# A change to a kernel

A Trainium2 kernel in raw Bass. Each change is traced through the code before it is run; then its result is given, and at the end why.

## The inputs

From the reference program:

~~~python
D_MODEL = 1024
BATCH = 1
SEQ = 512
DEPTH = 1
DEC_BATCH = 8
DEC_SEQ = 1
PAST_LEN = 2048
PAGE_SIZE = 128
M_HEADS = 4
M_HEAD_DIM = 128
M_WIDTH = M_HEADS * M_HEAD_DIM
M_CONV = 4
M_CHUNK = 64
A_HEADS = 8
A_KV_HEADS = 2
A_HEAD_DIM = 64
A_WIDTH = A_HEADS * A_HEAD_DIM
A_GROUP = A_HEADS // A_KV_HEADS
A_SCALE = A_HEAD_DIM ** -0.5
CMP_STRIDE = 16
CMP_BLOCK = 2 * CMP_STRIDE
CMP_HIDDEN = A_HEAD_DIM
SEL_BLOCK = 64
N_SEL = 16
WINDOW = 512
Q_BLOCK = 128
R_HEADS = 8
R_HEAD_DIM = 64
R_WIDTH = R_HEADS * R_HEAD_DIM
R_DECAY_RANK = 64
R_A_RANK = 64
R_GATE_RANK = 128
R_COLS = 3 * R_WIDTH + R_DECAY_RANK + R_A_RANK + R_GATE_RANK
LN_X_EPS = 64e-5
D_FF = ((-(-8 * D_MODEL // 3)) + 255) // 256 * 256
IN_SPLITS = (2 * M_WIDTH, M_WIDTH, M_WIDTH, 2 * M_HEADS,
             A_WIDTH, 6 * A_KV_HEADS * A_HEAD_DIM, 3 * A_HEADS,
             R_COLS, 3 * D_MODEL)
IN_COLS = sum(IN_SPLITS)
RMS_EPS = 1e-6
NEG = -1e30
FORCE = 1e9
~~~

The reference program's inputs, by name, type and shape:

~~~text
x_prompt: float32 [1, 512, 1024]
x_sample: float32 [8, 1, 1024]
cache_cmp_k: float32 [1, 160, 128, 2, 64]
cache_cmp_v: float32 [1, 160, 128, 2, 64]
cache_slc_k: float32 [1, 160, 128, 2, 64]
cache_slc_v: float32 [1, 160, 128, 2, 64]
cache_win_k: float32 [1, 8, 512, 2, 64]
cache_win_v: float32 [1, 8, 512, 2, 64]
state_mlstm_conv: float32 [1, 8, 3, 1024]
state_mlstm_C: float32 [1, 8, 4, 128, 128]
state_mlstm_n: float32 [1, 8, 4, 128]
state_mlstm_m: float32 [1, 8, 4]
state_rwkv_shift: float32 [1, 8, 1, 1792]
state_rwkv: float32 [1, 8, 8, 64, 64]
page_table: int32 [8, 16]
norm1_g: float32 [1, 1024]
w_in: float32 [1, 1024, 8224]
mlstm_if_bias: float32 [1, 2, 4]
mlstm_conv_w: float32 [1, 4, 1024]
mlstm_conv_b: float32 [1, 1024]
nsa_cmp_pe: float32 [1, 2, 32, 64]
nsa_cmp_w1: float32 [1, 2, 2048, 64]
nsa_cmp_w2: float32 [1, 2, 64, 64]
rwkv_mu: float32 [1, 1792]
rwkv_w0: float32 [1, 512]
rwkv_w2: float32 [1, 64, 512]
rwkv_a0: float32 [1, 512]
rwkv_a2: float32 [1, 64, 512]
rwkv_g2: float32 [1, 128, 512]
rwkv_k_k: float32 [1, 512]
rwkv_k_a: float32 [1, 512]
rwkv_r_k: float32 [1, 8, 64]
rwkv_ln_g: float32 [1, 512]
rwkv_ln_b: float32 [1, 512]
w_branch_m: float32 [1, 512, 1024]
w_branch_a: float32 [1, 512, 1024]
w_branch_r: float32 [1, 512, 1024]
w_out: float32 [1, 1024, 1024]
norm2_g: float32 [1, 1024]
w_gate_up: float32 [1, 1024, 5632]
w_down: float32 [1, 2816, 1024]
final_norm_g: float32 [1024]
~~~

## The kernel

This version passes the check below. Parts that the changes do not touch are left out, as marked.

~~~python
from contextlib import ExitStack
import concourse.bass as bass
from concourse import mybir
import numpy as np
F32 = mybir.dt.float32
I32 = mybir.dt.int32
ALU = mybir.AluOpType
ACT = mybir.ActivationFunctionType
AX = mybir.AxisListType
D, T, NS = 1024, 512, 8
TOK = T + NS
HALF = TOK // 2
KT = D // 128
MH, MD = 4, 128
NPAGE, PAGE = 16, 128
# ... lines 16 to 62 left out
    at, cols, out = 0, {}, []
# ... lines 64 to 68 left out
def block_selector():
    e = np.zeros((128, NPAGE, 2, 64))
# ... lines 71 to 80 left out
class Counts:
# ... lines 82 to 96 left out
    def moved(self, name, *index, lane=""):
        return self._add(f"moved_{name}{lane}", (name, *index), 16)
# ... lines 99 to 103 left out
    def at(self, *name):
        key, value = self.known[name] if self.known else ("pe_steps", 1)
        return self.sem(key), value
def v3(ap, a):
    return ap.rearrange("p (a n) -> p a n", a=a)
def build(nc, io, known, phases):
    ctx = ExitStack()
    with ctx:
        counts = Counts(nc, ctx, known)
        sem, step, tile_done, moved, so_far, at = (counts.sem, counts.step, counts.tile_done, counts.moved,
                                                   counts.so_far, counts.at)
# ... lines 115 to 121 left out
        gate_rows = nc.dram_tensor("gate_rows", (24, 128, TOK), F32).ap()
# ... lines 123 to 125 left out
        ring = sb("ring", RING * 1024)
# ... lines 127 to 200 left out
        def spill_act(act, i, bank):
            if i:
                act.wait_ge(*at("gate_out", i - 1))
            nc.scalar.activation(halves(gst[:, :]), pair(bank), ACT.Sigmoid).then_inc(*step("act", "g_sig", i))
            act.wait_ge(*so_far("act"))
            act.dma_start(gate_rows[i], gst[:, :]).then_inc(*moved("gate_out", i))
# ... lines 207 to 1111 left out
        UNITS = [(qt, g, br) for qt in range(4) for g in range(2) for br in range(2)]
        KB = [(i, kb) for i, (qt, g, br) in enumerate(UNITS) for kb in range(qt + 1)]
# ... lines 1114 to 1162 left out
        def gates_in(p, i):
            if i >= 2:
                p.wait_ge(*at("b_merged", i - 2))
            p.wait_ge(*at("gate_out", GATE_ORDER.index(BRANCHES[i])))
            p.dma_start(GIN[i % 2], gate_rows[GATE_ORDER.index(BRANCHES[i])]).then_inc(*moved("gate_in", i, lane=i % 2))
        XP = Pb[0].rearrange("p j n -> p (j n)").rearrange("p (kv j l n) -> p kv j l n", kv=2, j=2, l=16)
        HBANK = (3, 4, 6, 7)
        class Attn:
            def pe(pe):
# ... lines 1172 to 1177 left out
                for i, br in enumerate((3, 5)):
                    for st in range(4):
                        ins = nc.tensor.transpose(PS[:, i, st * 128:(st + 1) * 128], KV[:, br, st * 128:(st + 1) * 128], id128)
# ... lines 1181 to 1222 left out
                def scores(i):
                    qt, g, br = UNITS[i]
# ... lines 1225 to 1228 left out
                    for j in range(4):
                        ins = nc.tensor.matmul(PS[:, j, 0:W], Q[q, j, qt * 128:W], KV[q, (2, 4)[br], 0:W], start=True, stop=True)
                    ins.then_inc(*step("pe", "sc_ps", i))
                scores(0)
                for i, (qt, g, br) in enumerate(UNITS):
                    if g == 0 and br == 0:
# ... lines 1235 to 1241 left out
                    if br == 0:
# ... lines 1243 to 1246 left out
                    for kb in range(qt + 1):
# ... lines 1248 to 1253 left out
                        ins = nc.tensor.matmul(PS[:, o, :], VR2[:, br, kb, :], PTb[n % 2], start=False, stop=br == 1 and kb == qt)
                        ins.then_inc(*step("pe", "pv", n))
                pe.wait_ge(*so_far("pe"))
            def act(act):
# ... lines 1258 to 1268 left out
                for i, (qt, g, br) in enumerate(UNITS):
                    if g == 0 and br == 0:
# ... lines 1271 to 1290 left out
                    if br == 1:
# ... lines 1292 to 1295 left out
            def dve(v):
# ... lines 1297 to 1317 left out
                def cmp(qt):
# ... lines 1319 to 1359 left out
                for i, (qt, g, br) in enumerate(UNITS):
                    if g == 0 and br == 0:
                        cmp(qt)
# ... lines 1363 to 1367 left out
                    h = 8 * (br + 1) + 4 * g
# ... lines 1369 to 1378 left out
                            v.wait_ge(*at("pt_ps", n))
                            if n >= 2:
                                v.wait_ge(*at("pv", n - 2))
                            nc.vector.tensor_copy(PTb[n % 2], PS[:, 4, :]).then_inc(*step("dve", "pt", n))
                        stall_dve(v, stall_kb(i, kb))
            def pool(p):
                p.dma_start(w1d.rearrange("p kv j l h -> p (kv j l h)"), io["w1d"]).then_inc(*moved("w1d"))
                p.dma_start(w1.rearrange("p kv l j h -> p (kv l j h)"), io["w1"]).then_inc(*moved("w1"))
                p.dma_start(ped, io["pe"]).then_inc(*moved("ped"))
                p.dma_start(w2, io["w2"]).then_inc(*moved("w2"))
                p.wait_ge(*at("a_evac", 9))
                p.dma_start(io["o_kv"], KVr).then_inc(*moved("kv_out"))
                p.wait_ge(*at("table"))
                key_pages(p, 0, 1)
                for i in range(2):
                    gates_in(p, i)
                for b in range(NS):
                    p.dma_start(io["o_winp"][b], io["win"][:, b, :, 1:512].rearrange("p k n -> k p n")).then_inc(*moved("win_out"))
                for i in range(2, 16):
                    gates_in(p, i)
                p.wait_ge(*at("win_out"))
                p.wait_ge(*at("kv_out"))
        a = KEEP
        NSLOT = 23
        WIN = [Qr[:, i * 512:(i + 1) * 512] for i in range(2)]
        HIDS = take(512)
        HID, HSGs = HIDS[:, 0:256], HIDS[:, 256:512]
        KCs = take(128)
        QD = take(NS * 8).rearrange("p (b h) -> p b h", b=NS)
        SC_ = take(NSLOT * 64).rearrange("p (s n) -> p s n", s=NSLOT)
        VCs = take(NS * 128).rearrange("p (b f) -> p b f", b=NS)
        MXs, SMs = take(192), take(192)
        MXT = take(1)
        DGm = take(192)
        GBs = take(192)
        spent = w1d.rearrange("p kv j l h -> p (kv j l h)")
        ONEW = spent[:, 2048:4096].rearrange("p (k b f) -> p k b f", k=2, b=NS)
        BSEL = spent[:, 0:2048].rearrange("p (g n) -> p g n", g=NPAGE)
        OH = spent[:, 0:1024]
        PGRP = take(16)
        RANK, RSEL = take(NBLK), take(NBLK)
        TOP8 = take(8)
        ADDT = take(16)
        ADD = take(256).rearrange("p (g n) -> p g n", g=NPAGE)
        G24D = take(192)
        VPw = [ap.rearrange("p (g f) -> p g f", g=4) for ap in (
            Qr[:, 1024:1536], Qr[:, 1536:2048], KVr[:, 0:512], KVr[:, 512:1024], SGe[:, 0:512], HIDS, *WIN)]
        base = TOP - 4680 - KT * TOK - TOK - 128 - 2 * NPAGE * 384
        assert a <= base and base + NPAGE * 384 >= attn_end
        PG = [region(base + x * NPAGE * 384, NPAGE * 384).rearrange("p (g k n) -> p g k n", g=NPAGE, k=3) for x in (1, 0)]
        tab = region(TOP - 4680 - KT * TOK - TOK - 128, 128).bitcast(I32)
        VP = [PG[i // 3].rearrange("p g k n -> p (g k n)")[:, i % 3 * 2048:(i % 3 + 1) * 2048].rearrange("p (g f) -> p g f", g=NPAGE)
              for i in range(6)] + [xn[:, i * 2048:(i + 1) * 2048].rearrange("p (g f) -> p g f", g=NPAGE) for i in range(2)]
        VORDER = (6, 7, 0, 1, 2, 3, 4, 5)
        LAST_GATE = max(f for f, (kind, _) in enumerate(FILL_ITEMS) if kind == "gate")
        assert a <= TOP - 4680, a
        SLOTS = {"sel": (0, 17), "win": (17, 22), "cmp": (22, 23)}
        def page(queue, b, pg):
            n_pool = io["pages"].shape[0]
            return bass.ds(queue.value_load(tab[0:1, b * NPAGE + pg:b * NPAGE + pg + 1], min_val=0, max_val=n_pool - 1), 1)
        def key_pages(queue, b, lane):
            if b >= 2:
                queue.wait_ge(*at("s_sc_ps", b - 2))
                queue.wait_ge(*at("s_hid_ps", b - 2))
            for pg in range(lane, NPAGE, 2):
                queue.dma_start(PG[b % 2][:, pg], io["pages"][page(queue, b, pg)].rearrange("a p k n -> p (a k) n")).then_inc(
                    *moved("pages", b, lane, lane=2 * lane + b % 2))
        def value_pages(queue, b, lane):
            if b < 6:
# ... lines 1448 to 1454 stand in the diff
        class Sample:
            def pe(pe):
                pe.wait_ge(*at("g24d"))
                ins = nc.tensor.matmul(PS[:, 7, 0:192], C("ones")[0:24, :], G24D[0:24, :], start=True, stop=True)
                ins.then_inc(*step("pe", "gb_ps"))
                for i, kv in enumerate((3, 5)):
                    for b in range(NS):
                        ins = nc.tensor.transpose(PS[0:1, 3 + 2 * i + b // 4, b % 4 * 128:b % 4 * 128 + 128], KV[:, kv, T + b:T + b + 1], id128)
                ins.then_inc(*step("pe", "new_v_ps"))
                pe.wait_ge(*at("new_v"))
                pe.wait_ge(*at("gb"))
                pe.wait_ge(*at("qd"))
                for b in range(NS + 2):
                    if b < NS:
                        p_ = PG[b % 2]
                        for lane in range(2):
                            pe.wait_ge(*at("pages", b, lane))
                        if b >= 1:
                            pe.wait_ge(*at("s_x", b - 1))
                        for kv in range(2):
                            for l in range(8):
                                ins = nc.tensor.matmul(PS[:, kv, 0:256], w1[:, kv, l, :, :].rearrange("p j h -> p (j h)"),
                                                       p_[:, :, kv, l * 16:(l + 1) * 16], start=l == 0, stop=l == 7)
                        ins.then_inc(*step("pe", "s_hid_ps", b))
                    if b >= 2:
                        c = b - 2
                        pe.wait_ge(*at("s_kvc", c))
                        if c >= 1:
                            pe.wait_ge(*at("s_cmp_scores", c - 1))
                        ins = nc.tensor.matmul(PS[0:127, 6, 0:8], KCs[:, 0:127], QD[:, c, :], start=True, stop=True)
                        ins.then_inc(*step("pe", "s_cmp_ps", c))
                    if 1 <= b <= NS:
                        c = b - 1
                        pe.wait_ge(*at("s_x", c))
                        if c >= 1:
                            pe.wait_ge(*at("s_hid_parts", c - 1))
                        for kv in range(2):
                            for g in range(2):
                                for j in range(2):
                                    n = g * 128 + j
                                    ins = nc.tensor.matmul(PS[64 * g:64 * g + 64, 7, kv * 128:kv * 128 + 127], id128[:, 64 * j:64 * j + 64],
                                                           HALVES[c % 2][kv][:, n:n + 127], start=j == 0, stop=j == 1)
                        ins.then_inc(*step("pe", "s_hc_ps", c))
                    if b < NS:
                        if b >= 1:
                            pe.wait_ge(*at("s_scores", b - 1))
                        for pg in range(NPAGE):
                            ins = nc.tensor.matmul(PS[:, 2, pg * 8:pg * 8 + 8], p_[:, pg, 2, :], QD[:, b, :], start=True, stop=True)
                        nc.tensor.matmul(PS[0:1, 2, 128:136], KV[:, 2, T + b:T + b + 1], QD[:, b, :], start=True, stop=True)
                        pe.wait_ge(*at("win", b))
                        for i in range(4):
                            nc.tensor.matmul(PS[:, 2, 136 + i * 8:144 + i * 8], WIN[b % 2][:, i * 128:(i + 1) * 128], QD[:, b, :], start=True, stop=True)
                        ins = nc.tensor.matmul(PS[0:1, 2, 168:176], KV[:, 4, T + b:T + b + 1], QD[:, b, :], start=True, stop=True)
                        ins.then_inc(*step("pe", "s_sc_ps", b))
                    if 1 <= b <= NS:
                        c = b - 1
                        pe.wait_ge(*at("s_hid", c))
                        if c >= 1:
                            pe.wait_ge(*at("s_kvc", c - 1))
                        for g in range(2):
                            q = slice(64 * g, 64 * g + 64)
                            nc.tensor.matmul(PS[q, 3, 0:127], w2[q, 0:64], HID[q, 0:127], start=True, stop=True)
                        for g in range(2):
                            q = slice(64 * g, 64 * g + 64)
                            ins = nc.tensor.matmul(PS[0:127, 4 + g, 0:64], HID[q, 128:255], w2[q, 64:128], start=True, stop=True)
                        ins.then_inc(*step("pe", "s_kvc_ps", c))
                def softmax(br):
                    pe.wait_ge(*at("s_max", br))
                    ins = nc.tensor.transpose(PS[0:64, 0, 0:128], MXs[:, 0:64], id128)
                    ins.then_inc(*step("pe", "s_maxt_ps", br))
                    pe.wait_ge(*at("s_maxd", br))
                    ins = nc.tensor.matmul(PS[:, 1, 0:64], C("ones")[0:64, :], DGm[0:64, 0:64], start=True, stop=True)
                    ins.then_inc(*step("pe", "s_maxb_ps", br))
                    pe.wait_ge(*at("s_sum", br))
                    ins = nc.tensor.matmul(PS[:, 2, 0:64], C("ones"), SMs[:, 0:64], start=True, stop=True)
                    ins.then_inc(*step("pe", "s_sum_ps", br))
                pe.wait_ge(*at("s_cmp_scores", NS - 1))
                softmax("cmp")
                pe.wait_ge(*at("pgrp"))
                ins = nc.tensor.matmul(PS[0:16, 3, 0:NBLK], PGRP, C("covers"), start=True, stop=True)
                ins.then_inc(*step("pe", "rank_ps"))
                pe.wait_ge(*at("rsel"))
                ins = nc.tensor.transpose(PS[0:32, 4, 0:16], RSEL[0:16, 0:32], id128[0:16, 0:16])
                ins.then_inc(*step("pe", "addt_ps"))
                pe.wait_ge(*at("addt"))
                pe.wait_ge(*at("blocksel"))
                for pg in range(NPAGE):
                    ins = nc.tensor.matmul(PS[:, 3, pg * 16:pg * 16 + 16], BSEL[0:32, pg, :], ADDT[0:32, :], start=True, stop=True)
                ins.then_inc(*step("pe", "add_ps"))
                softmax("sel")
# ... lines 1545 to 1554 stand in the diff
                        nc.tensor.matmul(out[pg % 4], SC_[:, pg, o], VP[b][:, pg, :], start=pg < 4, stop=False, tile_position=(0, 32 * (pg % 4)))
                    for i in range(4):
                        nc.tensor.matmul(out[i], SC_[:, 17 + i, o], VPw[b][:, i, :], start=False, stop=i == 3, tile_position=(0, 32 * i))
                    nc.tensor.matmul(out[0], SC_[0:1, 16, o], ONEW[0:1, 0, b, :], start=False, stop=True, tile_position=(0, 0))
                    nc.tensor.matmul(out[1], SC_[0:1, 21, o], ONEW[0:1, 1, b, :], start=False, stop=True, tile_position=(0, 32))
                    ins = nc.tensor.matmul(out[2], SC_[0:127, 22, o], VCs[0:127, b, :], start=False, stop=True, tile_position=(0, 64))
                    ins.then_inc(*step("pe", "s_pv", b))
                for x in range(2):
                    pe.wait_ge(*at("s_o", x))
                    for b in range(4 * x, 4 * x + 4):
                        ins = nc.tensor.matmul(PS[:, 5, b * 8:b * 8 + 8], OH[:, b * 128:b * 128 + 128],
                                               C("fold")[:, b % 4 * 8:b % 4 * 8 + 8], start=True, stop=True)
                ins.then_inc(*step("pe", "s_o_ps"))
                pe.wait_ge(*so_far("pe"))
            def act(act):
                for b in range(NS + 1):
                    if b < NS:
                        act.wait_ge(*at("s_hid_ps", b))
                        if b >= 2:
                            act.wait_ge(*at("s_hc_ps", b - 2))
                        for kv in range(2):
                            nc.scalar.copy(HALVES[b % 2][kv].rearrange("p (g s n) -> p g s n", g=2, s=NPAGE),
                                           PS[:, kv, 0:256].rearrange("p (s g n) -> p g s n", g=2, s=NPAGE)).then_inc(*step("act", "s_x", b))
                    if b >= 1:
                        act.wait_ge(*at("s_hc_ps", b - 1))
                        if b >= 2:
                            act.wait_ge(*at("s_kvc_ps", b - 2))
                        for kv in range(2):
                            src = PS[:, 7, kv * 128:kv * 128 + 127]
                            nc.scalar.activation(HID[:, kv * 128:kv * 128 + 127], src, ACT.Identity, bias=PEB[:, kv:kv + 1]).then_inc(*step("act"))
                            nc.scalar.activation(HSGs[:, kv * 128:kv * 128 + 127], src, ACT.Sigmoid, bias=PEB[:, kv:kv + 1]).then_inc(*step("act", "s_hid_parts", b - 1))
                for br in ("cmp", "sel", "win"):
# ... lines 1587 to 1597 stand in the diff
                nc.vector.tensor_tensor(G24D[0:24, :].rearrange("p (r b h) -> p r b h", r=3, b=NS),
                                               g24[0:24, T:TOK].unsqueeze(1).unsqueeze(3).broadcast_to([24, 3, NS, 8]),
                                               id128[0:24, 0:24].rearrange("p (r h) -> p r h", r=3).unsqueeze(2).broadcast_to([24, 3, NS, 8]),
                                               ALU.mult).then_inc(*step("dve", "g24d"))
                nc.vector.memset(QD, 0.0).then_inc(*step("dve"))
                v.wait_ge(*so_far("dve"))
                for g in range(2):
                    q = slice(64 * g, 64 * g + 64)
                    nc.vector.tensor_copy(QD[q, :, 4 * g:4 * g + 4], Q[q, :, T:TOK].rearrange("p j b -> p b j")).then_inc(*step("dve", "qd"))
                v.wait_ge(*at("gb_ps"))
                nc.vector.tensor_copy(GBs, PS[:, 7, 0:192]).then_inc(*step("dve", "gb"))
                v.wait_ge(*at("new_v_ps"))
                nc.vector.tensor_copy(ONEW[0:1].rearrange("p k b f -> p (k b f)").rearrange("p (a n) -> p a n", a=4), PS[0:1, 3:7, :]).then_inc(*step("dve", "new_v"))
                for b in range(NS + 2):
                    if b >= 2:
                        c = b - 2
                        v.wait_ge(*at("s_cmp_ps", c))
                        nc.vector.tensor_scalar(SC_[0:127, 22, c * 8:c * 8 + 8], PS[0:127, 6, 0:8], SCALE, None, ALU.mult).then_inc(*step("dve", "s_cmp_scores", c))
                    if b < NS:
                        o = slice(b * 8, b * 8 + 8)
                        v.wait_ge(*at("s_sc_ps", b))
                        nc.vector.tensor_scalar(SC_[:, 0:16, o], PS[:, 2, 0:128].rearrange("p (s h) -> p s h", s=16), SCALE, None, ALU.mult).then_inc(*step("dve"))
                        nc.vector.tensor_scalar(SC_[0:1, 16, o], PS[0:1, 2, 128:136], SCALE, None, ALU.mult).then_inc(*step("dve"))
                        nc.vector.tensor_scalar(SC_[:, 17:21, o], PS[:, 2, 136:168].rearrange("p (s h) -> p s h", s=4), SCALE, None, ALU.mult).then_inc(*step("dve"))
                        nc.vector.tensor_scalar(SC_[0:1, 21, o], PS[0:1, 2, 168:176], SCALE, None, ALU.mult).then_inc(*step("dve", "s_scores", b))
                    if 1 <= b <= NS:
                        c = b - 1
                        v.wait_ge(*at("s_hid_parts", c))
                        nc.vector.tensor_tensor(v3(HID, 2)[:, :, 0:127], v3(HID, 2)[:, :, 0:127], v3(HSGs, 2)[:, :, 0:127], ALU.mult).then_inc(*step("dve", "s_hid", c))
                        v.wait_ge(*so_far("dve"))
                        v.wait_ge(*at("s_kvc_ps", c))
                        nc.vector.tensor_copy(KCs[:, 0:127], PS[:, 3, 0:127]).then_inc(*step("dve"))
                        nc.vector.tensor_copy(v3(VCs[0:127, c, :], 2), PS[0:127, 4:6, 0:64]).then_inc(*step("dve", "s_kvc", c))
                v.wait_ge(*so_far("dve"))
                nc.vector.tensor_scalar(SC_[:, 17, :], SC_[:, 17, :], C("first"), None, ALU.add).then_inc(*step("dve"))
                v.wait_ge(*so_far("dve"))
                def softmax(br, gate):
                    a_, b_ = SLOTS[br]
                    n = b_ - a_
                    S = SC_[:, a_:b_, :]
                    nc.vector.tensor_reduce(MXs[:, 0:64], S.rearrange("p s n -> p n s"), AX.X, ALU.max).then_inc(*step("dve", "s_max", br))
                    v.wait_ge(*so_far("dve"))
                    v.wait_ge(*at("s_maxt_ps", br))
                    nc.vector.tensor_reduce(MXT[0:64, :], PS[0:64, 0, 0:128], AX.X, ALU.max).then_inc(*step("dve"))
                    v.wait_ge(*so_far("dve"))
                    nc.vector.tensor_scalar(DGm[0:64, 0:64], id128[0:64, 0:64], MXT[0:64, :], None, ALU.mult).then_inc(*step("dve", "s_maxd", br))
                    v.wait_ge(*so_far("dve"))
                    v.wait_ge(*at("s_maxb_ps", br))
                    nc.vector.tensor_tensor(S, S, PS[:, 1, 0:64].unsqueeze(1).broadcast_to([128, n, 64]), ALU.subtract).then_inc(*step("dve", "s_sub", br))
                    v.wait_ge(*so_far("dve"))
                    v.wait_ge(*at("s_exp", br))
                    nc.vector.tensor_reduce(SMs[:, 0:64], S.rearrange("p s n -> p n s"), AX.X, ALU.add).then_inc(*step("dve", "s_sum", br))
                    v.wait_ge(*so_far("dve"))
                    v.wait_ge(*at("s_sum_ps", br))
                    nc.vector.reciprocal(SMs[:, 64:128], PS[:, 2, 0:64]).then_inc(*step("dve"))
                    v.wait_ge(*so_far("dve"))
                    if br == "cmp":
                        nc.vector.tensor_tensor(MXs[:, 64:128], SC_[:, 22, :], SMs[:, 64:128], ALU.mult).then_inc(*step("dve"))
                        v.wait_ge(*so_far("dve"))
                        nc.vector.tensor_reduce(PGRP, MXs[:, 64:128].rearrange("p (g j) -> p g j", j=4), AX.X, ALU.add).then_inc(*step("dve", "pgrp"))
                        v.wait_ge(*so_far("dve"))
                    nc.vector.tensor_tensor(SMs[:, 64:128], SMs[:, 64:128], GBs[:, gate * 64:(gate + 1) * 64], ALU.mult).then_inc(*step("dve"))
                    v.wait_ge(*so_far("dve"))
                    nc.vector.tensor_tensor(S, S, SMs[:, 64:128].unsqueeze(1).broadcast_to([128, n, 64]), ALU.mult).then_inc(*step("dve", "s_p"))
                    v.wait_ge(*so_far("dve"))
                softmax("cmp", 0)
                r = slice(0, 16)
                v.wait_ge(*at("rank_ps"))
                nc.vector.tensor_copy(RANK[r, :], PS[r, 3, 0:NBLK]).then_inc(*step("dve"))
                v.wait_ge(*so_far("dve"))
                nc.vector.memset(RANK[r, 0:1], 1e9).then_inc(*step("dve"))
                v.wait_ge(*so_far("dve"))
                nc.vector.memset(RANK[r, NBLK - 2:NBLK], 1e9).then_inc(*step("dve"))
                v.wait_ge(*so_far("dve"))
                for _ in range(2):
                    nc.vector.max(TOP8[r, :], RANK[r, :]).then_inc(*step("dve"))
                    v.wait_ge(*so_far("dve"))
                    nc.vector.match_replace(RSEL[r, :], TOP8[r, :], RANK[r, :], -3e38).then_inc(*step("dve"))
                    v.wait_ge(*so_far("dve"))
                    nc.vector.tensor_copy(RANK[r, :], RSEL[r, :]).then_inc(*step("dve"))
                    v.wait_ge(*so_far("dve"))
                nc.vector.tensor_scalar(RSEL[r, :], RANK[r, :], -1e37, NEG, ALU.is_gt, ALU.mult).then_inc(*step("dve", "rsel"))
                v.wait_ge(*so_far("dve"))
                v.wait_ge(*at("addt_ps"))
                nc.vector.tensor_copy(ADDT[0:32, :], PS[0:32, 4, 0:16]).then_inc(*step("dve", "addt"))
                v.wait_ge(*so_far("dve"))
                v.wait_ge(*at("add_ps"))
                nc.vector.tensor_copy(ADD, PS[:, 3, 0:256].rearrange("p (g n) -> p g n", g=NPAGE)).then_inc(*step("dve"))
                v.wait_ge(*so_far("dve"))
                S4 = SC_[:, 0:16, :].rearrange("p s (g j) -> p s g j", j=4)
                for j in range(4):
                    nc.vector.tensor_tensor(S4[:, :, :, j], S4[:, :, :, j], ADD, ALU.add).then_inc(*step("dve"))
                v.wait_ge(*so_far("dve"))
# ... lines 1691 to 1697 stand in the diff
                for g in range(2):
                    q = slice(64 * g, 64 * g + 64)
                    nc.vector.tensor_copy(YA[q, :, T:TOK], O[q, :, 4 * g:4 * g + 4].rearrange("p b j -> p j b")).then_inc(*step("dve", "ya"))
            def pool(p):
                p.dma_start(BSEL[0:32].rearrange("p g n -> p (g n)"), io["blocksel"]).then_inc(*moved("blocksel"))
                p.wait_ge(*at("qd"))
                for b in range(NS):
                    if b >= 1:
                        key_pages(p, b, 1)
                    if b >= 2:
                        p.wait_ge(*at("s_sc_ps", b - 2))
                    p.dma_start(WIN[b % 2], io["win"][:, b, 0, :]).then_inc(*moved("win", b, lane=b % 2))
                for b in VORDER:
                    value_pages(p, b, 1)
        a = 0
        a = KT * TOK
        SG = [take(TOK) for _ in range(2)]
        PR = [take(TOK) for _ in range(2)]
        X2r = take(KT * TOK)
        X2 = tiles(X2r, KT)
        SQ2 = take(KT * TOK)
        assert a < TOP - 4680
        GA_IN = tiles(region(14560, KT * TOK), KT)
        class Merge:
            def pe(pe):
                for m in range(8):
                    if m >= 4:
                        pe.wait_ge(*at("gated", m - 4))
                    product(pe, start["merge"] + m, m % 4, YA, kts=4)
                for m in range(8):
                    if m == 0:
                        pe.wait_ge(*at("merged"))
                    if m >= 4:
                        pe.wait_ge(*at("x2", m - 4))
                    product(pe, start["out"] + m, m % 4, MG)
                pe.wait_ge(*so_far("pe"))
            def act(act):
                squares_act(act, "norm2", X2, SQ2t, range(KT), "x2")
            def dve(v):
                for m in range(8):
                    v.wait_ge(*at("gate_a_in", m))
                    v.wait_ge(*at("tile", start["merge"] + m))
                    nc.vector.tensor_tensor(halves(PR[m % 2]), pair(m % 4), halves(GA_IN[:, m, :]), ALU.mult).then_inc(*step("dve", "gated", m))
                    v.wait_ge(*so_far("dve"))
                    nc.vector.tensor_tensor(MG[:, m, :], MG[:, m, :], PR[m % 2], ALU.add).then_inc(*step("dve", "merged"))
                v.wait_ge(*so_far("dve"))
                v.wait_ge(*at("x_again"))
                for m in range(8):
                    v.wait_ge(*at("tile", start["out"] + m))
                    nc.vector.tensor_tensor(halves(X2[:, m, :]), pair(m % 4), halves(X2[:, m, :]), ALU.add).then_inc(*step("dve", "x2", m))
                    if m:
                        add_square(v, "norm2", SQ2t, m - 1)
# ... lines 1750 to 1755 stand in the diff
        UNITS_F = ([("up", i) for i in range(12)] + [("down", p) for p in range(4)]
                   + [("up", i) for i in range(12, FT)] + [("down", 4 + p) for p in range(4)])
        DOWN_K = (6, 5)
        LASTN = len(UNITS_F) - 1
        XT = SQ2.rearrange("p (s k n) -> p s k n", s=4, k=4)
        HB = region(14560, 7 * 6 * HALF).rearrange("p (s j n) -> p s j n", s=7, j=6)
        UPW = [region(25480, 2048), ring[:, 0:2048], ring[:, 2048:4096]]
        SUMW = [region(33220 + 2304 * x, 2304) for x in range(2)]
        E1 = [region(x * HALF, HALF) for x in range(2)]
        U2, U3 = region(2 * HALF, HALF), region(3 * HALF, HALF)
        GTF = [region(2080 + x * 1040, TOK) for x in range(2)]
        SGF = [region(2080 + x * 1040 + TOK, TOK) for x in range(2)]
        DWN = [region(27528 + 768 * x, 768) for x in range(7)] + [region(4160, 768)]
        def blocks(n):
            kind, i = UNITS_F[n]
            if kind == "up":
                raw = [UPW[i % 3][:, x * 512:(x + 1) * 512] for x in range(4)]
                own = [SUMW[n % 2][:, x * 512:(x + 1) * 512] for x in range(4)]
            else:
                w = DOWN_K[i // 4] * 128
                a11, a12, a21, a22 = (DWN[4 * (i % 2) + x][:, 0:w] for x in range(4))
                raw = [a11, a12, a21, a22]
                own = [SUMW[n % 2][:, x * 768:x * 768 + w] for x in range(2)] + [a21, SUMW[n % 2][:, 1536:1536 + w]]
            return raw, own
        def factors(n):
            kind, i = UNITS_F[n]
            (a11, a12, a21, a22), (s1, s2, s3, s4) = blocks(n)
            if kind == "up":
                b11, b21, b22 = XN[:, 0:4, 0:HALF], XN[:, 4:8, 0:HALF], XN[:, 4:8, HALF:TOK]
                t1, t2, t3, t4 = (XT[:, x] for x in range(4))
            else:
                k = DOWN_K[i // 4]
                b11, t3, b21, b22, t1, t2, t4 = (HB[:, x, 0:k] for x in range(7))
            return {1: (a11, b11), 2: (a12, b21), 3: (s4, b22), 4: (a22, t4), 5: (s1, t1), 6: (s2, t2), 7: (s3, t3)}
        def weight_sums(v, n):
            kind, i = UNITS_F[n]
            v.wait_ge(*at("ffn_w", n))
            if n >= 2:
                v.wait_ge(*at("f3", n - 2))
                v.wait_ge(*at("f7", n - 2))
            (a11, a12, a21, a22), (s1, s2, s3, s4) = blocks(n)
            nc.vector.tensor_tensor(s1, a21, a22, ALU.add).then_inc(*step("dve", "f_s1", n))
            v.wait_ge(*so_far("dve"))
            nc.vector.tensor_tensor(s2, s1, a11, ALU.subtract).then_inc(*step("dve", "f_s2", n))
            nc.vector.tensor_tensor(s3, a11, a21, ALU.subtract).then_inc(*step("dve", "f_s3", n))
            v.wait_ge(*so_far("dve"))
            nc.vector.tensor_tensor(s4, a12, s2, ALU.subtract).then_inc(*step("dve", "f_s4", n))
        ORDER_F = (1, 5, 2, 6, 3, 7, 4)
        def bank_f(n, x):
            return (7 * n + ORDER_F.index(x)) % 8
        def product_ps(n, x):
            return PS[:, bank_f(n, x), 0:HALF]
        class Ffn:
            def pe(pe):
                norm_pe(pe, "norm2", SQ2t)
                for n, (kind, i) in enumerate(UNITS_F):
                    of = factors(n)
                    kts = 4 if kind == "up" else DOWN_K[i // 4]
                    def quad(x):
                        q = 7 * n + ORDER_F.index(x) - 8
                        if q >= 0:
                            pe.wait_ge(*at("f_out", q // 7, ORDER_F[q % 7]))
                        w, src = of[x]
                        for k in range(kts):
                            if n == 0 and x == 1:
                                pe.wait_ge(*at("norm2", "out", k))
                            ins = nc.tensor.matmul(product_ps(n, x), w[:, k * 128:(k + 1) * 128], src[:, k, :],
                                                   start=k == 0, stop=k == kts - 1)
# ... lines 1824 to 1916 left out
                        v.wait_ge(*so_far("dve"))
                        b11, b12, b21, b22, t1, t2, t4 = (HB[:, x, j, :] for x in range(7))
                        if not odd:
                            nc.vector.tensor_tensor(t1, b12, b11, ALU.subtract).then_inc(*step("dve", "ht", i, 1))
                        else:
                            nc.vector.tensor_tensor(t2, b22, t1, ALU.subtract).then_inc(*step("dve"))
                            nc.vector.tensor_tensor(b12, b22, b12, ALU.subtract).then_inc(*step("dve"))
                            v.wait_ge(*so_far("dve"))
                            nc.vector.tensor_tensor(t4, b21, t2, ALU.subtract).then_inc(*step("dve", "ht", i, 4))
                    else:
                        m = 2 * (i % 4)
                        x11, x12, x21, x22 = (X2[:, m + a_, b_ * HALF:(b_ + 1) * HALF] for a_ in range(2) for b_ in range(2))
                        nc.vector.tensor_tensor(x11, x11, e1, ALU.add).then_inc(*step("dve"))
                        v.wait_ge(*so_far("dve"))
                        nc.vector.tensor_tensor(x11, product_ps(n, 2), x11, ALU.add).then_inc(*step("dve", "f_out", n, 2))
                        nc.vector.tensor_tensor(x12, product_ps(n, 5), x12, ALU.add).then_inc(*step("dve"))
                        nc.vector.tensor_tensor(x22, product_ps(n, 5), x22, ALU.add).then_inc(*step("dve", "f_out", n, 5))
                        v.wait_ge(*at("f6", n))
                        nc.vector.tensor_tensor(U2, product_ps(n, 6), e1, ALU.add).then_inc(*step("dve", "f_out", n, 6))
                        v.wait_ge(*so_far("dve"))
                        nc.vector.tensor_tensor(x12, x12, U2, ALU.add).then_inc(*step("dve"))
                        v.wait_ge(*so_far("dve"))
                        v.wait_ge(*at("f3", n))
                        nc.vector.tensor_tensor(x12, product_ps(n, 3), x12, ALU.add).then_inc(*step("dve", "f_out", n, 3))
                        if i >= 4:
                            counts.name_last("dve", "x3", m)
                        v.wait_ge(*at("f7", n))
                        nc.vector.tensor_tensor(U3, product_ps(n, 7), U2, ALU.add).then_inc(*step("dve", "f_out", n, 7))
                        v.wait_ge(*so_far("dve"))
                        nc.vector.tensor_tensor(x22, x22, U3, ALU.add).then_inc(*step("dve"))
                        nc.vector.tensor_tensor(x21, x21, U3, ALU.add).then_inc(*step("dve"))
                        v.wait_ge(*so_far("dve"))
                        v.wait_ge(*at("f4", n))
                        nc.vector.tensor_tensor(x21, product_ps(n, 4), x21, ALU.add).then_inc(*step("dve", "f_out", n, 4))
                        counts.name_last("dve", "f_done", n)
                        if i >= 4:
                            counts.name_last("dve", "x3", m + 1)
                            for t in range(m - 1, m + 1):
                                if t >= 0:
                                    add_square(v, "normf", SQ2t, t)
                add_square(v, "normf", SQ2t, KT - 1)
                norm_dve(v, "normf", X2, XN, "gf")
            def pool(p):
                for k in range(0, KT, 2):
                    p.wait_ge(*at("normf", "out", k + 1))
                    o = slice(k * TOK, (k + 2) * TOK)
                    p.dma_start(io["o_y"][:, o], xn[:, o]).then_inc(*moved("y_out"))
                p.wait_ge(*at("y_out"))
        table = {"norm1": Norm1, "rwkv": Rwkv, "mlstm": Mlstm, "attn": Attn, "sample": Sample, "merge": Merge, "ffn": Ffn}
        order = [table[n] for n in phases]
        block = ctx.enter_context(nc.Block())
        def run(eng, name, programs):
            for i, program in enumerate(programs):
                program(eng)
                meet(eng, name, i)
        @block.sync
        def _(sp):
            def sample_pages():
                sp.wait_ge(sem("phase_left"), 3 * 4)
                sp.dma_start(tab[0:1, :], io["table"]).then_inc(*moved("table"))
                sp.wait_ge(*at("table"))
                for b in range(NS):
                    key_pages(sp, b, 0)
                    if b == 0:
                        for g in range(start["fill"], start["merge"]):
                            weights_in(g)
                        sp.wait_ge(sem("phase_left"), 4 * 4)
                for b in VORDER[0:2]:
# ... lines 1985 to 1995 stand in the diff
                    sp.wait_ge(sem("tile_done"), g - RING + 1)
                n = PIECES[g] * 128
                sp.dma_start(ring[:, g % RING * 1024:g % RING * 1024 + n], io["w"][g, :, 0:n]).then_inc(
                    *moved("weights", g, lane=g % RING))
            sp.wait_ge(*at("x"))
            for g in range(start["fill"]):
                weights_in(g)
            sample_pages()
            for g in range(start["merge"] + RING, len(PIECES)):
                weights_in(g)
            for n, (kind, i) in enumerate(UNITS_F):
                if n == 1:
                    sp.wait_ge(sem("tile_done"), len(PIECES))
                if kind == "up":
                    if i >= 3:
                        sp.wait_ge(*at("f4", n - 3 if i < 12 or i >= 15 else n - 7))
                    for x in range(2):
                        sp.dma_start(UPW[i % 3][:, x * 1024:(x + 1) * 1024], io["w_up"][2 * i + x]).then_inc(*moved("ffn_w", n, lane=i % 3))
                else:
                    if i >= 2:
                        sp.wait_ge(*at("f4", n - 2 if i % 4 >= 2 else n - 12))
                    w = DOWN_K[i // 4] * 128
                    for x in (0, 2, 3, 1):
                        sp.dma_start(DWN[4 * (i % 2) + x][:, 0:w], io["w_down"][4 * i + x, :, 0:w]).then_inc(*moved("ffn_w", n, lane=3 + i % 2))
        @block.tensor
        def _(eng):
            run(eng, "pe", [phase.pe for phase in order])
        @block.scalar
        def _(eng):
            run(eng, "act", [phase.act for phase in order])
        @block.vector
        def _(eng):
            run(eng, "dve", [phase.dve for phase in order])
        @block.gpsimd
        def _(eng):
            run(eng, "pool", [phase.pool for phase in order])
        return counts.found
OUTS = {"o_y": (128, KT * TOK), "o_kv": (128, 6 * TOK), "o_winp": (NS, 2, 128, 511),
        "o_conv": (128, 8 * 3 * (1 + NS)), "o_pC": (128, MH * 128), "o_pn": (128, MH), "o_pm": (4, 1),
        "o_sC": (128, NS * MH * 128), "o_sn": (128, MH * NS), "o_sm": (4, NS),
        "o_shift": (128, 14 * (1 + NS)), "o_pS": (128, 256), "o_sS": (128, 2048)}
def pack(i):
    f = np.float32
    A = {k: np.asarray(v) for k, v in i.items()}
    def per_feature(v):
        v = v.reshape(-1, v.shape[-1] // 128, 128)
        return v.transpose(2, 1, 0).reshape(128, -1)
    w_in = A["w_in"][0]
    sizes = (1024, 512, 512, 8, 512, 768, 24, 1792, 3072)
    at = np.concatenate([[0], np.cumsum(sizes)])
    m_qk, m_v, m_o, m_if, a_q, a_kv, a_g, r_c, mer = (w_in[:, at[n]:at[n + 1]] for n in range(9))
    small = np.zeros((D, 128), f)
    small[:, 0:24], small[:, 32:36], small[:, 64:68] = a_g, m_if[:, 0:4], m_if[:, 4:8]
    q = a_q.reshape(D, 2, 4, 64).transpose(0, 2, 1, 3).reshape(D, 512)
    tiles = []
    def add(w):
        k, n = w.shape[0] // 128, w.shape[1] // 128
        t = np.zeros((n, 128, 8, 128), f)
        t[:, :, 0:k] = w.reshape(k, 128, n, 128).transpose(2, 1, 0, 3)
        tiles.append(t)
    def gate(i):
        m, b = GATE_ORDER[i]
        add(mer[:, b * D + m * 128:b * D + m * 128 + 128])
    add(r_c)
    for i in range(7):
        gate(i)
    add(m_o)
    add(m_qk[:, 0:896])
# ... lines 2064 to 2120 left out
    out["win_v"] = A["cache_win_v"][0].reshape(NS, 4, 128, 128).transpose(2, 0, 1, 3)
# ... lines 2122 to 2141 left out
        arrays, io = {}, {}
# ... lines 2143 to 2167 left out
~~~

## The check

Each version is built for the chip and then run in the instruction-level simulator with its race detector on. The run must end, and the outputs must be finite and agree with the reference within bounds. A version can fail by a data race, a semaphore race, a deadlock, NaN or inf, wrong values, a read of memory that it has not written, or a refusal by the build. The simulator fills memory that was never written with NaN and refuses most reads of bytes that still belong to an earlier tile.

## Change 1, to the kernel above

~~~diff
--- before.py
+++ after.py
@@ -1448,7 +1448,7 @@
                 queue.wait_ge(*at("s_sc_ps", NS - 2 + b // 3))
             else:
                 queue.wait_ge(*at("tile", start["fill"] + LAST_GATE))
-            for pg in (range(0, 6), range(6, 11), range(11, NPAGE))[lane]:
+            for pg in range(lane, NPAGE, 2):
                 queue.dma_start(VP[b][:, pg], io["pages_v"][page(queue, b, pg)].rearrange("a p n -> p (a n)")).then_inc(
                     *moved("pages_v", b, lane, lane=NS * lane + b))
         HALVES = [[ap[:, :] for ap in ST], [XS[:, :], US[:, :]]]
@@ -1545,10 +1545,10 @@
                 softmax("win")
                 pe.wait_ge(*at("s_p"))
                 pe.wait_ge(*at("new_v"))
-                for b in range(NS):
+                for b in VORDER:
                     o = slice(b // 4 * 32, b // 4 * 32 + 32)
                     out = [PS[32 * c:32 * c + 32, 6 + b // 4, b % 4 * 128:b % 4 * 128 + 128] for c in range(4)]
-                    for lane in range(3):
+                    for lane in range(2):
                         pe.wait_ge(*at("pages_v", b, lane))
                     pe.wait_ge(*at("windows_v", b))
                     for pg in range(NPAGE):
@@ -1587,11 +1587,6 @@
                     act.wait_ge(*at("s_sub", br))
                     a_, b_ = SLOTS[br]
                     nc.scalar.activation(SC_[:, a_:b_, :], SC_[:, a_:b_, :], ACT.Exp).then_inc(*step("act", "s_exp", br))
-                    if br == "cmp":
-                        for b in VORDER[0:5]:
-                            value_pages(act, b, 2)
-                for b in VORDER[5:]:
-                    value_pages(act, b, 2)
             def dve(v):
                 nc.vector.memset(SC_, NEG).then_inc(*step("dve", "sc_zero"))
                 v.wait_ge(*so_far("dve"))
@@ -1691,7 +1686,7 @@
                 softmax("sel", 1)
                 softmax("win", 2)
                 for x in range(2):
-                    v.wait_ge(*at("s_pv", 4 * x + 3))
+                    v.wait_ge(*at("s_pv", VORDER[5 + 2 * x]))
                     nc.vector.tensor_copy(OH[:, x * 512:(x + 1) * 512], PS[:, 6 + x, :]).then_inc(*step("dve", "s_o", x))
                 v.wait_ge(*at("s_o_ps"))
                 O = PS[:, 5, 0:64].rearrange("p (b h) -> p b h", b=NS)
@@ -1750,6 +1745,7 @@
                 add_square(v, "norm2", SQ2t, KT - 1)
             def pool(p):
                 for m in range(8):
+                    p.wait_ge(*at("gate_out", 16 + m))
                     p.dma_start(GA_IN[:, m, :], gate_rows[16 + m]).then_inc(*moved("gate_a_in", m, lane=m))
                 p.dma_start(X2r, io["x"]).then_inc(*moved("x_again"))
         SQ2t = tiles(SQ2, KT)
@@ -1985,11 +1981,14 @@
                     value_pages(sp, b, 0)
                 for g in range(start["merge"], start["merge"] + RING):
                     weights_in(g)
-                for b in VORDER[2:]:
+                for b in VORDER[2:5]:
                     value_pages(sp, b, 0)
                 sp.wait_ge(*at("qd"))
                 sp.wait_ge(*at("s_kvc_ps", NS - 1))
-                for b in range(NS):
+                for b in VORDER[0:5]:
+                    sp.dma_start(VPw[b], io["win_v"][:, b]).then_inc(*moved("windows_v", b, lane=b))
+                for b in VORDER[5:]:
+                    value_pages(sp, b, 0)
                     sp.dma_start(VPw[b], io["win_v"][:, b]).then_inc(*moved("windows_v", b, lane=b))
             def weights_in(g):
                 if g >= RING:
~~~

### Trace

1. The diff, hunk by hunk.
 - (a) `value_pages`: the page split over three lanes becomes `range(lane, NPAGE, 2)`. Touches `VP[b][:, pg]` and semaphores `moved_pages_v{8*lane+b}`.
 - (b) PE value loop: `range(NS)` becomes `VORDER` = 6,7,0,1,2,3,4,5, and the lane waits go from 3 to 2. Touches PSUM banks 6 and 7 and the order of the `s_pv` steps.
 - (c) ACT: both `value_pages(act, b, 2)` loops go.
 - (d) DVE: `s_pv` waits move from 3 and 7 to `VORDER[5 + 2 * x]`.
 - (e) Merge pool: new wait on `gate_out` 16+m before each `GA_IN` load.
 - (f) SP: value pages for 3,4,5 move behind the first five window loads, and window loads follow VORDER.

2. Page coverage. Lane 0 gives 0,2,...,14 and lane 1 gives 1,3,...,15: eight each, all sixteen. SP calls lane 0 for `VORDER[0:2]`, `[2:5]` and `[5:]`, so each sample once. Pool calls lane 1 for all of VORDER. With (c) no lane-2 call is left, and the PE loop waits only on lanes 0 and 1, so no wait names an increment that has gone. Each semaphore `8*lane+b` (0 to 15) belongs to one (b, lane) pair and takes 8 × 16 = 128. Several DMAs in flight share it, which the Trainium skill (DMA: Bandwidth & Descriptors) warns makes an intermediate value meaningless. The wait uses `at("pages_v", b, lane)`, recorded under one name for all eight calls. The body of `_add` is left out, but the name is the same as before and the passing kernel waited on groups of six or five this way.

3. Do some pages land earlier than before, on bytes still read? The third-lane pages 11..15 used to go out after `s_exp` of "cmp"; now they follow the waits in `value_pages` without that one.
 - b = 0..2 wait on `s_sc_ps` 6, and VP 0..2 lie in PG[0]. PG[0] holds even samples; its last is b=6. Within PE trip b=6 the readers are the `s_hid_ps` matmuls, then the sixteen with `p_[:, pg, 2, :]`, and only afterwards the `s_sc_ps` step. The Trainium skill (TensorE) says matmuls start and complete in program order, so both readers are finished.
 - b = 3..5: `NS - 2 + b // 3` = 7, PG[1], last sample 7, same closure.
 - b = 6,7 go into xn after tile `start["fill"] + LAST_GATE`. Late pages of b=6 cover xn columns 1408..2047, of b=7 3456..4095. The first pages of the same samples already landed after that same wait, over tiles 0..6 of xn, so a later product over all of xn would collide with those as well. The fill list is left out; the printed lines name no later reader of the old contents of xn.

4. PE order and banks. `out` uses bank `6 + b // 4`, column `b % 4 * 128`. Trips: b=6,7 write bank 7 columns 256..511; b=0..3 fill bank 6; b=4,5 write bank 7 columns 0..255. Does the `start` of b=4 damage samples 6 and 7? The start flag clears written-bits over the bank in that quadrant, not data. Groups 6 and 7 are closed by then (`s_pv` of each is past), so nothing accumulates into them again. Within one sample, pg 0..3 carry `start=True`, one per 32-partition quadrant, and pg 4..15 accumulate; unchanged. Data survive.

5. First write of bank 7 now comes first instead of fifth. Earlier readers of bank 7: `GBs` copy (PE waits `gb`), and ACT's `s_hid_parts` 7. DVE's `s_hid` 7 follows `s_hid_parts` 7, and PE waited on `s_hid` 7 before `s_kvc_ps` 7. Bank 6 was read for `s_cmp_scores` 7, on which PE waits before `softmax("cmp")`. No reader is open on either bank.

6. DVE copies. x=0: `VORDER[5]` = 3. Steps counted in issue order are 6,7,0,1,2,3, so all of 0..3, that is all of bank 6, is written: 128 partitions by 512 columns. DVE then reads bank 6 while PE writes bank 7 for 4 and 5; different banks do not collide by the skill's PSUM page. x=1: `VORDER[7]` = 5, the last trip, so bank 7 has 6,7 and 4,5. The old wait on 7 would have been met too early; the new index matches. `step` counts on one PE semaphore in issue order, so the wait is single-valued. OH takes `spent` 0..1023 over BSEL; BSEL's matmuls preceded `add_ps`, which DVE already awaited. PE's fold matmuls wait on `s_o` x.

7. SP order, deadlock question. Sequence: pages 6,7 (tile wait), weights of merge, pages 0,1,2 (`s_sc_ps` 6), `qd`, `s_kvc_ps` 7, windows 6,7,0,1,2, then for 3,4,5 pages (`s_sc_ps` 7) and window. PE reaches `s_kvc_ps` 7 in trip b=8 using `pages`, `win` and DVE/ACT steps, none of which need value pages. Key pages on SP were issued before. PE then consumes in the same order 6,7,0,1,2,3,4,5. Pool has key pages and WIN loads first, then value pages; the WIN waits need `s_sc_ps` b-2 only. No cycle.

8. Window targets. VPw[6], VPw[7] are WIN[0], WIN[1], last read by `s_sc_ps` 6 and 7, both before `s_kvc_ps` 7 on PE. VPw[5] is HIDS: HID is read by `s_kvc_ps` 7 and HSGs by DVE's `s_hid` 7, which precedes it. VPw[0], VPw[1] reuse Qr; `qd` ends the copies into QD. VPw[2..4] are KVr and SGe; every window still follows both waits, plus `phase_left` 4*4 and pool's `kv_out` wait in Attn.

9. Removed ACT block. Its waits were those inside `value_pages` (tile and `s_sc_ps`), and what remains of ACT's `br` loop is the three Exp calls gated by `s_sub`. Those descend from later PE steps, so ACT loses no order that a printed consumer relies on. Its Merge work waits on `x2`.

10. Added wait `at("gate_out", 16 + m)`. `spill_act` moves under `("gate_out", i)`, and before spill i ACT waits on `gate_out` i-1, so counts of 16 are serialised: for m=0 the value is 17 × 16, for m=7 24 × 16. No other DMA can supply them. `gate_rows` has 24 rows, so index 23 exists. The spills belong to the fill, whose tiles are awaited in earlier phases, so the wait cannot stand before its producer. It only adds order between the DRAM write and read.

11. Weighing. No certain fault was found, and no possible one survives on the printed lines. The riskiest new access is DVE's copy of bank 6 or 7 under the reordered PE loop; `s_pv` of `VORDER[5 + 2 * x]` closes it by naming the last sample of each bank. Next is the earlier landing of pages 11..15, closed by `s_sc_ps` 6 or 7 and the tile wait. Left-out fill lines leave a small remainder. The forecast is a pass.

Verdict before the run: it passes the check (chance of passing: 88 in 100).

### Result

The version passed the check. It also gave the right result on a Trainium2 chip.

## Why change 1 passed

A near version failed with a data race:

~~~text
RaceCondition: Single-core race (core 0)
READ(gate_rows) without proper synchronization with prior op WRITE(gate_rows) that updates moved_gate_out to 384, but this READ only waited on moved_gate_out >= 368. Both are SDMA packets (numbered per (queue, engine) ring, over the whole run, in the order their producers registered them): prior is packets on HWDGE queue of Activation (qActDynamicHW) engines 0,1,2,3,4,5,6,7,8,9,10,11,12,13,14,15 (#23 on engine 0); current is packets on SWDGE queue 0 (qPoolDynamic) engines 0,1,2,3,4,5,6,7,8,9,10,11,12,13,14,15 (#194 on engine 0): different DMA queues, and nothing but a waited semaphore orders p [cut]
[cut]
~~~

From that version to this one:

~~~diff
--- before.py
+++ after.py
@@ -1746,4 +1746,5 @@
             def pool(p):
                 for m in range(8):
+                    p.wait_ge(*at("gate_out", 16 + m))
                     p.dma_start(GA_IN[:, m, :], gate_rows[16 + m]).then_inc(*moved("gate_a_in", m, lane=m))
                 p.dma_start(X2r, io["x"]).then_inc(*moved("x_again"))
~~~

The easiest place to break is the Merge load `p.dma_start(GA_IN[:, m, :], gate_rows[16 + m])`. It reads DRAM rows that ACT wrote in `act.dma_start(gate_rows[i], gst[:, :])`. The added `p.wait_ge(*at("gate_out", 16 + m))` orders them: for m=7 the value is 24 × 16 = 384.

The near version lacks only that line. Its message names a write that brings `moved_gate_out` to 384 and a read that knew only 368. 368 is 23 × 16, the value ACT awaits through `act.wait_ge(*at("gate_out", i - 1))` before spill 23, so other waits likely carried it to Pool. The last spill stayed uncovered; the pair is likely `gate_rows[23]` and m=7.

The passing kernel had no such wait. Its likely protection is the removed `value_pages(act, b, 2)`: those loads followed the spills on ACT's queue, and PE waited for them through lane 2. The Trainium skill (DMA page) says a semaphore increment lands only after every earlier write from that SDMA engine. The change removes this indirect cover and puts the direct wait in its place.

The deciding rule, from the message, is that only a waited semaphore orders DMAs on different queues. The skill agrees: a dependent DMA needs the first one's completion semaphore.

The trace in hindsight. Step 10 decided it: the `gate_out` wait, 272 for m=0 and 384 for m=7, orders the spill before the load.

Step 9 is false: "ACT loses no order that a printed consumer relies on". The lane-2 loads likely carried the completion of the last spill to Pool's `gate_rows` read, and the near version, without the new wait, raced there.

Step 10's "whose tiles are awaited in earlier phases" rested on left-out fill lines, as did step 3's closing of later xn readers. The pass settles the doubts over deadlock, over the page loads and over the order of banks 6 and 7 for the simulator; the result also reports a right result on the chip.

To carry over. When DMAs are taken off a queue, check which earlier writes on that queue were known to be complete only through their semaphores, and whether each later reader of those writes now waits on the write's own semaphore.
